# A change to a kernel

A Trainium2 kernel in Tile. Each change is traced through the code before it is run; then its result is given, and at the end why.

## The inputs

From the reference program:

~~~python
D_MODEL = 1024
BATCH = 1
SEQ = 256
DEPTH = 2
GRID_W = 64
CTX_LEN = 256
RET_HEADS = 4
RET_HD = 128
RET_W = RET_HEADS * RET_HD
RET_CHUNK = 128
RET_GN_EPS = 1e-5
NA_HEADS = 8
NA_HD = 64
NA_W = NA_HEADS * NA_HD
NA_KR_MAX = 8
NA_KC = 16
MIX_W = RET_W + NA_W
IN_W = 4 * RET_W + 3 * NA_W
RWKV_HD = 64
RWKV_HEADS = D_MODEL // RWKV_HD
DECAY_LORA = 64
AAA_LORA = 64
GATE_LORA = 160
RWKV_GN_EPS = 64e-5
FFN_HIDDEN = 2816
N_EXPERTS = 8
TOP_K = 2
EXPERT_HIDDEN = 3584
N_EVEN = (DEPTH + 1) // 2
N_ODD = DEPTH // 2
ROPE_BASE = 10000.0
NORM_EPS = 1e-6
F32 = jnp.float32
kernel_name = 'hybrid_retention_natten_rwkv7_moe_dit'
~~~

The reference program's inputs, by name, type and shape:

~~~text
x: float32 [1, 256, 1024]
c: float32 [1, 1024]
ctx: float32 [1, 256, 1024]
c_ctx: float32 [1024]
ada_w: float32 [2, 1024, 6144]
ada_b: float32 [2, 6144]
norm_mix_w: float32 [2, 1024]
norm_ffn_w: float32 [2, 1024]
ev_w_in: float32 [1, 1024, 3584]
ev_ret_decay_f: float32 [1, 4]
ev_ret_decay_b: float32 [1, 4]
ev_ret_gn_w: float32 [1, 512]
ev_na_qn_w: float32 [1, 64]
ev_na_kn_w: float32 [1, 64]
ev_na_rpb: float32 [1, 8, 15, 31]
ev_w_out: float32 [1, 1024, 1024]
ev_ffn_w13: float32 [1, 1024, 5632]
ev_ffn_w2: float32 [1, 2816, 1024]
od_mu: float32 [1, 6, 1024]
od_w_rkv: float32 [1, 3, 1024, 1024]
od_w0: float32 [1, 2, 1024]
od_w1: float32 [1, 2, 1024, 64]
od_w2: float32 [1, 2, 64, 1024]
od_a0: float32 [1, 2, 1024]
od_a1: float32 [1, 2, 1024, 64]
od_a2: float32 [1, 2, 64, 1024]
od_g1: float32 [1, 1024, 160]
od_g2: float32 [1, 160, 1024]
od_k_k: float32 [1, 1024]
od_k_a: float32 [1, 1024]
od_r_k: float32 [1, 1024]
od_ln_w: float32 [1, 1024]
od_ln_b: float32 [1, 1024]
od_w_o: float32 [1, 1024, 1024]
od_router: float32 [1, 1024, 8]
od_moe_w13: float32 [1, 8, 1024, 7168]
od_moe_w2: float32 [1, 8, 3584, 1024]
~~~

## The kernel

This version passes the check below. Parts that the changes do not touch are left out, as marked.

~~~python
from contextlib import ExitStack
import concourse.bass as bass
import concourse.tile as tile
from concourse import mybir
from concourse._compat import with_exitstack
F32 = mybir.dt.float32
F32R = mybir.dt.float32r
BF16 = mybir.dt.bfloat16
I32 = mybir.dt.int32
AF = mybir.ActivationFunctionType
ALU = mybir.AluOpType
AX = mybir.AxisListType
PSUM = bass.MemoryType.PSUM
D = 1024
KC = 8
ADA_PE = (4, 5, 6)
SOLVE_AT = 1
MERGE_AT = 4
NTOK = 512
LAT = 256
FFC = 22
NE = 8
EH = 3584
CH = 64
DECAY_C = 0.6065306597126334
LN2 = 0.6931471805599453
_VCOLS = [("ada_b0", 48), ("ada_b1", 48), ("nmw0", 8), ("nmw1", 8), ("nfw0", 8), ("nfw1", 8),
          ("gnw", 4), ("qnw", 1), ("knw", 1), ("mu", 48), ("w0", 16), ("a0", 16), ("k_k", 8), ("k_a", 8),
          ("r_k", 8), ("decf", 4), ("decb", 4)]
VOFF, NV = {}, 0
# ... lines 31 to 33 left out
_CCOLS = [("ident", 128), ("blkones", 128), ("iota", 128), ("tri", 128), ("mask", 256), ("reset", 512),
          ("iota8", 8), ("tokcol", 8)]
COFF, NC_A = {}, 0
# ... lines 37 to 39 left out
_BCOLS = [("perm", 128), ("cos", 256), ("sin", 256)]
BOFF, NC_B = {}, 0
# ... lines 42 to 45 left out
def body(ctx: ExitStack, tc: tile.TileContext, A, out, dbg=None):
    nc = tc.nc
    V, S, G, T = nc.vector, nc.scalar, nc.gpsimd, nc.tensor
    cp = ctx.enter_context(tc.tile_pool(name="cp", bufs=1))
    xcs, wps = ExitStack(), ExitStack()
    xcp = xcs.enter_context(tc.tile_pool(name="xcp", bufs=1, side="right"))
    wq = {}
    def open_weights(raw, w, **kw):
        wq["raw"], wq["w"] = raw, w
        wq["p"] = wps.enter_context(tc.tile_pool(name="wp", bufs=4, side="right", **kw))
    open_weights(3, 3)
    ps = ctx.enter_context(tc.tile_pool(name="ps", bufs=8, space=PSUM))
    def bank(name="bank"):
        return ps.tile([128, 512], F32, tag="bank", name=name)
    def dump(name, ap):
        if dbg and name in dbg:
            nc.sync.dma_start(dbg[name], ap)
    l0 = ExitStack()
    sp = l0.enter_context(tc.tile_pool(name="sp", bufs=1))
    sT = sp.tile([128, 2, D], F32, name="sT")
    nc.sync.dma_start(sT.rearrange("p a b -> p (a b)"),
                      bass.AP(tensor=A["cb"].tensor, offset=A["cb"].offset, ap=[[0, 128], [1, 2 * D]]))
    scol = sp.tile([128, KC, 2], F32, name="scol")
    nc.scalar.dma_start(scol, A["cbc"])
    vec = cp.tile([128, NV], F32, name="vec")
    nc.scalar.dma_start(vec, A["vec"])
    S.activation(sT, sT, AF.Silu)
    S.activation(scol, scol, AF.Silu)
    S.preload_act_table_set("natural_log_exp_and_others")
    cst = cp.tile([128, NC_A], F32, name="cst")
    def vcol(name, i=0, n=1):
        o = VOFF[name] + i
        return vec[:, o:o + n]
    def ccol(name, a=0, b=None):
        o = COFF[name]
        w = dict(_CCOLS)[name]
        return cst[:, o + a:o + (w if b is None else b)]
    ident = ccol("ident")
    blkones = ccol("blkones")
    ones = cp.tile([128, 128], F32, name="ones")
    V.memset(ones, 1.0)
    eps6 = cp.tile([128, 4], F32, name="eps6")
    V.memset(eps6[:, 0:1], 1e-6)
    V.memset(eps6[:, 1:2], 1e-5)
    V.memset(eps6[:, 2:3], 64e-5)
    V.memset(eps6[:, 3:4], 8.0 * LN2)
    xs = [cp.tile([128, KC, LAT], F32, name="xl"), xcp.tile([128, KC, LAT], F32, name="xc")]
    def load_raw(ap, n=2048):
        raw = wq.get("rp", wq["p"]).tile([128, 2048], F32, tag="raw", name="raw", bufs=wq["raw"])
        nc.sync.dma_start(raw[:, :n], ap)
        return raw
    def split(src, shape, tag, eng=None, bufs=None, pool=None, n=None):
        pool = pool or wq["p"]
        hi = pool.tile(shape, F32R, tag=tag + "h", name=tag + "h", bufs=bufs)
        lo = pool.tile(shape, F32R, tag=tag + "l", name=tag + "l", bufs=bufs)
        if n is not None:
            hi, lo = hi[:, :n], lo[:, :n]
        S.copy(hi, src)
        (eng or V).tensor_sub(lo, src, hi.bitcast(F32))
        return hi, lo
    def mm3(dst, ah, al, bh, bl, start, stop):
        T.matmul(dst, ah, bh, start=start, stop=False)
        T.matmul(dst, ah, bl, start=False, stop=False)
        T.matmul(dst, al, bh, start=False, stop=stop)
    late = []
    fill = {"ada": [], "n": -4}
    def run_late():
        while late:
            late.pop(0)()
    def ws_split(raw, j, kn=KC, eng=None):
        return split(raw[:, j * kn * 128:(j + 1) * kn * 128].rearrange("p (k m) -> p k m", k=kn), [128, kn, 128], "w",
                     bufs=wq["w"], eng=eng)
    def ws_linear(blocks, rhs, n, evac, per_block=2, kn=KC, eng=None, between=None, pre=()):
        m = 0
        for ap in blocks:
            if m >= len(pre):
                raw = load_raw(ap, per_block * kn * 128)
            for j in range(per_block):
                h, l = pre[m] if m < len(pre) else ws_split(raw, j, kn, eng)
                b = bank()
                for k in range(kn):
                    rh, rl = rhs(k)
                    mm3(b[:, :n], h[:, k], l[:, k], rh, rl, k == 0, k == kn - 1)
                    if k == kn // 2 - 1:
                        run_late()
                        if between:
                            between()
                r = evac(m, b)
                if r:
                    late.append(r)
                if between:
                    between()
                m += 1
    def spread_ada(every):
        def f():
            fill["n"] += 1
            if fill["n"] % every == 0 and fill["ada"]:
                ada_block(*fill["ada"].pop(0))
        return f
    mcol = {}
    for l in range(2):
        for s in range(2):
            mcol[l, s] = cp.tile([128, 48], F32, name=f"mcol{l}{s}")
    acol = {}
    def ada_block(l, b, ctx_too):
        raw = load_raw(A["ada"][l, b])
        for j in range(2):
            c = 2 * b + j
            for s in range(2):
                if s and not ctx_too:
                    continue
                scr = wq["p"].tile([128, D], BF16, tag="scr", name="scr", bufs=1)
                V.scalar_tensor_tensor(scr, raw[:, j * D:(j + 1) * D], 1.0, sT[:, s], op0=ALU.mult, op1=ALU.mult,
                                       accum_out=mcol[l, s][:, c:c + 1])
                V.tensor_add(mcol[l, s][:, c:c + 1], mcol[l, s][:, c:c + 1], vcol(f"ada_b{l}", c))
    def ada_block_pe(i):
        raw = load_raw(A["adac"][i]).rearrange("p (k m) -> p k m", k=KC)
        b = bank("ada")
        for j in range(2):
            for k in range(KC):
                T.matmul(b[:, 2 * j:2 * j + 2], raw[:, k, j * 128:(j + 1) * 128], scol[:, k], start=(k == 0),
                         stop=(k == KC - 1))
        c = 2 * ADA_PE[i]
        def add():
            for s in range(2):
                for j in range(2):
                    S.activation(mcol[0, s][:, c + j:c + j + 1], b[:, 2 * j + s:2 * j + s + 1], AF.Identity,
                                 bias=vcol("ada_b0", c + j))
        return add
    def mod_cols(l, s, which, dst):
        o = (3 * which + 1) * 8
        V.scalar_tensor_tensor(dst, mcol[l, s][:, o:o + KC], 1.0, vcol(("nmw" if which == 0 else "nfw") + str(l), 0, 8),
                               op0=ALU.add, op1=ALU.mult)
    def ssq_chunk(pool, b, k, n):
        sq = pool.tile([128, NTOK], F32, tag="tmp", name="sq", bufs=5)
        for s in range(n // LAT):
            S.activation(sq[:, s * LAT:(s + 1) * LAT], xs[s][:, k], AF.Square)
        return lambda: T.matmul(b[:, :n], ones, sq[:, :n], start=(k == 0), stop=(k == KC - 1))
    def rms_rstd(pool, n, b=None):
        if b is None:
            b = bank("ssq")
            for k in range(KC):
                ssq_chunk(pool, b, k, n)()
        rs = pool.tile([128, NTOK], F32, tag="rs", name="rs", bufs=1)
        S.activation(rs[:, :n], b[:, :n], AF.Ln, scale=1.0 / D, bias=eps6[:, 0:1])
        S.activation(rs[:, :n], rs[:, :n], AF.Exp, scale=-0.5)
        return rs
    def norm_mod(pool, l, which, n, hf=None, ssq=None, lo_eng=None, each=None):
        rs = rms_rstd(pool, n, ssq)
        ns = n // LAT
        al = [cp.tile([128, 8], F32, name=f"acol{l}{s}{which}") for s in range(ns)]
        sh = [mcol[l, s][:, 3 * which * 8:(3 * which + 1) * 8] for s in range(ns)]
        for s in range(ns):
            mod_cols(l, s, which, al[s])
        his, los = [], []
        for k in range(KC):
            t = pool.tile([128, NTOK], F32, tag="tmp", name="nt", bufs=5)
            for s in range(ns):
                V.scalar_tensor_tensor(t[:, s * LAT:(s + 1) * LAT], xs[s][:, k], al[s][:, k:k + 1],
                                       rs[:, s * LAT:(s + 1) * LAT], op0=ALU.mult, op1=ALU.mult)
            if hf is None:
                f = pool.tile([128, NTOK], F32, tag="tmp", name="nf", bufs=5)
                dst = [f[:, s * LAT:(s + 1) * LAT] for s in range(ns)]
            else:
                dst = hf(k)
            for s in range(ns):
                S.activation(dst[s], t[:, s * LAT:(s + 1) * LAT], AF.Identity,
                             bias=sh[s][:, k:k + 1])
            if hf is None:
                h, lo = split(f[:, :n], [128, n], "hx", bufs=9, pool=pool, eng=lo_eng and lo_eng(k))
                his.append(h)
                los.append(lo)
            if each:
                each(k)
        return his, los
    for b in range(8, 20):
        fill["ada"].append((0, b, True))
    adds = []
    def first_ada(q):
        for b in (q, 4 + q):
            if b in ADA_PE:
                adds.append(ada_block_pe(ADA_PE.index(b)))
            else:
                ada_block(0, b, True)
    hp = l0.enter_context(tc.tile_pool(name="hp", bufs=1))
    with tc.tile_pool(name="st", bufs=1) as wq["rp"]:
        wq["raw"] = 5
        first_ada(0)
        for s in range(2):
            nc.sync.dma_start(xs[s], A["xT"][s])
        ssq = bank("ssq")
        for k in range(KC):
            ssq_chunk(hp, ssq, k, NTOK)()
        for q in range(1, 4):
            first_ada(q)
        for f in adds:
            f()
        rp0 = wq.pop("rp")
        wq["raw"] = 3
        raw = load_raw(A["w_rq"][0])
        pre = [ws_split(raw, j, eng=G) for j in range(2)]
        wq["rp"] = rp0
        hh, hl = norm_mod(hp, 0, 0, NTOK, ssq=ssq, lo_eng=lambda k: G if k % 2 else V)
    del wq["rp"]
    wq["raw"] = 3
    at = ExitStack()
    ap_ = at.enter_context(tc.tile_pool(name="ap", bufs=1))
    cb = ap_.tile([128, NC_B], F32, name="cb")
    nc.scalar.dma_start(cb, A["cstb"])
    def bcol(name, a=0, b=None):
        o = BOFF[name]
        w = dict(_BCOLS)[name]
        return cb[:, o + a:o + (w if b is None else b)]
    def w2t(name):
        return ap_.tile([128, 512], F32, tag="w2", name=name, bufs=10)
    def w1t(name):
        return ap_.tile([128, LAT], F32, tag="w1", name=name, bufs=5)
    def c2t(name):
        return ap_.tile([128, 512], F32, tag="c2", name=name, bufs=17)
    hr = lambda k: (hh[k], hl[k])
    qk, sg, nqk, rv, nv = {}, {}, {}, {}, {}
    qnw8 = ap_.tile([128, 1], F32, name="qnw8")
    V.tensor_scalar(qnw8, vcol("qnw"), 0.125, None, op0=ALU.mult)
    def ev_rqk(which):
        def f(m, b):
# ... lines 271 to 275 left out
            def rest():
                pb = bank("rope")
                T.matmul(pb[:, :LAT], bcol("perm"), raw, start=True, stop=True)
                t2 = w1t("rt2")
                V.tensor_mul(t2, pb[:, :LAT], bcol("sin"))
                G.tensor_mul(raw, raw, bcol("cos"))
                G.tensor_add(d[:, :LAT], raw, t2)
            return rest
        return f
    def ev_rg(m, b):
        sg[m] = c2t("sg")
        S.activation(sg[m], b, AF.Silu)
    def ev_nqk(which):
        def f(m, b):
            sq = w2t("nsq")
            d = nqk[which, m] = c2t("nqk")
            S.activation(sq, b, AF.Square)
            def rest():
                sb = bank("nss")
                T.matmul(sb, blkones, sq, start=True, stop=True)
                S.activation(sq, sb, AF.Ln, scale=1.0 / 64, bias=eps6[:, 0:1])
                S.activation(sq, sq, AF.Exp, scale=-0.5)
                V.scalar_tensor_tensor(d, b, qnw8 if which == 0 else vcol("knw"), sq,
                                       op0=ALU.mult, op1=ALU.mult)
            return rest
        return f
    def tm_linear(name, dst, between=None):
        banks = [bank("tm") for _ in range(4)]
        for kh in range(2):
            raw = load_raw(A[name][kh])
            for kq in range(2):
                h, l = split(raw[:, kq * 1024:(kq + 1) * 1024].rearrange("p (k m) -> p k m", k=2),
                             [128, 2, 512], "w", bufs=wq["w"])
                for t in range(4):
                    for k2 in range(2):
                        k = kh * 4 + kq * 2 + k2
                        mm3(banks[t], hh[k][:, t * 128:(t + 1) * 128], hl[k][:, t * 128:(t + 1) * 128],
                            h[:, k2], l[:, k2], k == 0, k == KC - 1)
                run_late()
                if between:
                    between()
        for t in range(4):
            dst[t] = c2t("v")
            S.copy(dst[t], banks[t])
    def wblocks(name, a, b):
        return [A[name][i] for i in range(a, b)]
    ada2 = spread_ada(4)
    ws_linear(wblocks("w_rq", 0, 2), hr, NTOK, ev_rqk(0), between=ada2, pre=pre)
    nc.sync.dma_start(cst, A["cst"])
    lg = ap_.tile([128, 8], F32, name="lg")
    S.activation(lg[:, 0:4], vcol("decf", 0, 4), AF.Exp)
    S.activation(lg[:, 4:8], vcol("decb", 0, 4), AF.Exp)
    V.tensor_scalar(lg, lg, -1.0, None, op0=ALU.mult)
    tokdec = ap_.tile([128, 4, 2, 4], F32, name="tokdec")
    for i in range(4):
# ... lines 331 to 333 left out
    dmat = ap_.tile([128, 4, 512], F32, name="dmat")
# ... lines 335 to 338 left out
    for h in range(4):
# ... lines 340 to 344 left out
        G.tensor_add(dmat[:, h], e1, e2)
    ws_linear(wblocks("w_rk", 0, 2), hr, NTOK, ev_rqk(1), between=ada2)
    tm_linear("w_rv", rv, between=spread_ada(2))
    mix = {}
    def put_mix(j, f, eng=None):
        mix[j] = split(f, [128, NTOK], "hx", eng=eng or G, bufs=9, pool=hp)
    def retention(h):
# ... lines 352 to 387 left out
        mv = ap_.tile([128, 4, 2], F32, tag="mv", name="mv", bufs=2)
        for t4 in range(4):
            y = yr[:, t4]
            if t4 < 2:
                for i in range(2):
                    o = t4 * 256 + i * 128
                    V.scalar_tensor_tensor(y, cb2[:, o:o + 128], tokdec[:, 2 + i, t4, h:h + 1], y,
                                           op0=ALU.mult, op1=ALU.add)
            st6 = ap_.tile([128, 6], F32, tag="st6", name="st6", bufs=4)
            V.bn_stats(st6, y)
            V.bn_aggr(mv[:, t4], st6)
        rst = ap_.tile([128, 4], F32, tag="rst", name="rst", bufs=2)
        S.activation(rst, mv[:, :, 1], AF.Ln, bias=eps6[:, 1:2])
        S.activation(rst, rst, AF.Exp, scale=-0.5)
        for i in range(4):
            V.tensor_scalar(yr[:, i], yr[:, i], mv[:, i, 0:1], rst[:, i:i + 1], op0=ALU.subtract, op1=ALU.mult)
        yield
        yield
# ... lines 406 to 410 left out
    mf, live = {}, []
    def advance(gens):
        for g in list(gens):
            if next(g, 0) == 0:
                gens.remove(g)
    rets = [retention(h) for h in range(4)]
    tick = [0]
    def ret_tick():
        if tick[0] % 3 == 0 and rets:
            live.insert(0, rets.pop(0))
        tick[0] += 1
        advance(live)
    def ret_ada():
        ret_tick()
        ada2()
    ws_linear(wblocks("w_nq", 0, 2), hr, NTOK, ev_nqk(0), between=ret_ada)
    ws_linear(wblocks("w_nk", 0, 2), hr, NTOK, ev_nqk(1), between=ret_ada)
    ws_linear(wblocks("w_rg", 0, 2), hr, NTOK, ev_rg, between=ret_ada)
    tm_linear("w_nv", nv, between=ada2)
    while fill["ada"]:
        ada_block(*fill["ada"].pop(0))
    for h in range(4):
        V.tensor_mul(mf[h], mf[h], sg[h])
        put_mix(h, mf[h])
    obs = {}
    def attention(hp2, hh2, seg):
# ... lines 437 to 449 left out
        for qt in range(2):
# ... lines 451 to 454 left out
                V.tensor_add(sb[:, :LAT], sb[:, :LAT], bias[:, qt])
            mx = ap_.tile([128, 3], F32, tag="mx", name="mx", bufs=6)
            V.tensor_reduce(mx[:, 0:1], sb[:, :nk], axis=AX.X, op=ALU.max, negate=True)
            pe = w2t("pe")
            S.activation(pe[:, :nk], sb[:, :nk], AF.Exp, bias=mx[:, 0:1], accum_out=mx[:, 1:2])
            V.reciprocal(mx[:, 2:3], mx[:, 1:2])
            V.tensor_scalar(pe[:, :nk], pe[:, :nk], mx[:, 2:3], None, op0=ALU.mult)
            pes.append(pe)
        yield
        pt = ap_.tile([128, 4, LAT], F32, tag="pt", name="pt", bufs=2)
        for qt in range(2):
            tb = bank("pT")
            for kt2 in range(nkt):
                T.transpose(tb[:, kt2 * 128:(kt2 + 1) * 128], pes[qt][:, kt2 * 128:(kt2 + 1) * 128], ident)
            S.copy(pt[:, :nkt, qt * 128:(qt + 1) * 128], tb[:, :nk].rearrange("p (a b) -> p a b", a=nkt))
        yield
        for kt2 in range(nkt):
            T.matmul(ob[rows, :LAT], nv[(k0 // 128) + kt2][:, vcols], pt[:, kt2], start=(kt2 == 0),
                     stop=(kt2 == nkt - 1))
        if hh2 == 1:
            if seg == 0:
                obs["f", hp2] = w2t("mfn")
            f = obs["f", hp2]
            S.copy(f[:, seg * LAT:(seg + 1) * LAT], ob[:, :LAT])
            if seg == 1:
                put_mix(4 + hp2, f, eng=V if hp2 == 3 else None)
    def residual(l, gate, n, ssq=None):
        def f(m, b):
            for s in range(n // LAT):
                c = slice(s * LAT, (s + 1) * LAT)
                g = mcol[l, s][:, gate * 8 + m:gate * 8 + m + 1]
                V.scalar_tensor_tensor(xs[s][:, m], b[:, c], g, xs[s][:, m], op0=ALU.mult, op1=ALU.add)
            if ssq:
                return ssq_chunk(ssq[0], ssq[1], m, n)
        return f
    atts = [attention(hp2, hh2, seg) for hp2 in range(4) for hh2 in range(2) for seg in range(2)]
    def att_tick():
        if atts:
            live.insert(0, atts.pop(0))
        advance(live)
    for i in range(4):
        att_tick()
    ws_linear(wblocks("w_outa", 0, 2), lambda k: mix[k], NTOK, residual(0, 2, NTOK), per_block=4, kn=4,
              between=att_tick)
    while live or atts:
        att_tick()
    ssq = bank("ssq")
    ws_linear(wblocks("w_outb", 0, 2), lambda k: mix[4 + k], NTOK, residual(0, 2, NTOK, (hp, ssq)), per_block=4, kn=4)
    run_late()
    dump("x1", xs[0])
    at.close()
    hh, hl = norm_mod(hp, 0, 1, NTOK, ssq=ssq)
    fp = l0.enter_context(tc.tile_pool(name="fp", bufs=1))
    m0 = 0
    abl = [(0, b, True) for b in range(20, 24)] + [(1, b, b < 8) for b in range(24)]
    for gi, gk in enumerate((8, 8, 6)):
        hid = []
        for j in range(gk):
            pair = []
            ws_linear([A["w13"][m0 + j]], hr, NTOK, lambda m, b: pair.append(b))
            s = fp.tile([128, NTOK], F32, tag="fs", name="fs", bufs=3)
            S.activation(s, pair[0], AF.Silu)
            V.tensor_mul(s, s, pair[1])
            hid.append(split(s, [128, NTOK], "hid", eng=G, bufs=11, pool=fp))
            for i in range(2 if j % 4 == 1 else 1):
                if abl:
                    ada_block(*abl.pop(0))
        if gi == 2:
            ssq = bank("ssq")
        ws_linear([A[f"w2_{gi}"][b] for b in range(4)], lambda k: hid[k], NTOK,
                  residual(0, 5, NTOK, (hp, ssq) if gi == 2 else None), kn=gk)
        m0 += gk
    assert not abl
    run_late()
    l0.close()
    wps.close()
    open_weights(3, 4, reuse_waits="tile")
    NP, NG = 2, 4
    HR = [slice(0, 64), slice(64, 128)]
    masks = ccol("mask").rearrange("p (z k t) -> p z k t", z=2, k=2)
    l1 = ExitStack()
    q1 = l1.enter_context(tc.tile_pool(name="q1", bufs=1))
    dp = l1.enter_context(tc.tile_pool(name="dp", bufs=1, space=bass.MemoryType.DRAM))
    sgg = q1.tile([128, 2, LAT], F32, name="sgg")
    coef = q1.tile([128, 2, KC, 2], F32, name="coef")
    one_m_ka = q1.tile([128, 8], F32, name="omka")
    V.tensor_scalar(one_m_ka, vcol("k_a", 0, 8), -1.0, 1.0, op0=ALU.mult, op1=ALU.add)
    O_XA, O_TK, O_M, O_SK, O_R, W_CTX, W_LAT = 0, 1024, 2048, 2560, 3584, 2560, 4096
    drec = [dp.tile([128, 8, W_LAT], F32, name=f"drec{z}") for z in range(2)]
    dk = [dp.tile([128, NTOK], F32, name=f"dk{p}") for p in range(KC)]
    dkk = [dp.tile([128, NTOK], F32, name=f"dkk{p}") for p in range(KC)]
    dsa = [[dp.tile([128, 2, NTOK], F32, name=f"dsa{p}{z}") for z in range(2)] for p in range(KC)]
    dv = [dp.tile([128, 2, KC, 64], F32, name=f"dv{t}") for t in range(4)]
    pa = ExitStack()
    pp = pa.enter_context(tc.tile_pool(name="pp", bufs=1))
    ph = ExitStack()
    hpp = ph.enter_context(tc.tile_pool(name="hpp", bufs=1))
    def xtile(name):
        return hpp.tile([128, NTOK], F32, tag="tmp", name=name, bufs=5)
    hpad = hpp.tile([128, KC, 2, LAT + 2], F32, name="hpad")
    for s in range(2):
        G.memset(hpad[:, :, s, 0:1], 0.0)
        G.memset(hpad[:, :, s, LAT + 1:LAT + 2], 0.0)
    xx = hpp.tile([128, KC, NTOK], F32, name="xx")
    hv = [hpad[:, k, :, 1:LAT + 1] for k in range(KC)]
    def mixed(s, k, n, tag, bufs, pool, eng=None):
        f = xtile("xf")
        if n == NTOK:
            V.scalar_tensor_tensor(f.rearrange("p (s t) -> p s t", s=2), xx[:, k].rearrange("p (s t) -> p s t", s=2),
                                   vcol("mu", s * 8 + k), hv[k], op0=ALU.mult, op1=ALU.add)
        else:
            V.scalar_tensor_tensor(f[:, :n], xx[:, k, :n], vcol("mu", s * 8 + k), hpad[:, k, 0, 1:LAT + 1],
                                   op0=ALU.mult, op1=ALU.add)
        return split(f[:, :n], [128, n], tag, eng=eng or (G if k % 3 else V), bufs=bufs, pool=pool)
    def k_outer(ap, s, nm, n):
        raw = load_raw(ap, nm * 1024)
        ws = [split(raw[:, j * 1024:(j + 1) * 1024].rearrange("p (k m) -> p k m", k=KC), [128, KC, 128], "w",
                    bufs=wq["w"]) for j in range(nm)]
        bs = [bank("ko") for _ in range(nm)]
        for k in range(KC):
            rh, rl = mixed(s, k, n, f"xs{n}", 3, hpp)
            for (h, l), b in zip(ws, bs):
                mm3(b[:, :n], h[:, k], l[:, k], rh, rl, k == 0, k == KC - 1)
        return bs
    def stage(name):
        return hpp.tile([128, NTOK], F32, tag="stg", name=name, bufs=4)
    lora = hpp.tile([128, 2, NTOK], F32, name="lora")
    def ev_k(m, b):
        kf = stage("kf")
        S.copy(kf, b)
        nc.scalar.dma_start(dk[m], kf)
        kr, sq = stage("kr"), stage("sq")
        S.activation(kr, b, AF.Copy, scale=vcol("k_k", m))
        S.activation(sq, kr, AF.Square)
        def rest():
            b2 = bank("kss")
            T.matmul(b2, blkones, sq, start=True, stop=True)
            V.tensor_scalar(sq, b2, 1e-24, None, op0=ALU.max)
            S.activation(sq, sq, AF.Ln, scale=65536.0)
            S.activation(sq, sq, AF.Exp, scale=-0.5, bias=eps6[:, 3:4])
            V.tensor_mul(kr, kr, sq)
            nc.sync.dma_start(dkk[m], kr)
        return rest
    ws4 = []
    for b in range(2):
        raw = load_raw(A["wk"][b])
        ws4 += [ws_split(raw, j) for j in range(2)]
    kb = [bank("kb") for _ in range(4)]
    xk = []
    def k_chunk(k):
        t = xtile("xt").rearrange("p (s t) -> p s t", s=2)
        G.tensor_add(t, hpad[:, k, :, 0:LAT], hpad[:, k, :, 2:LAT + 2])
        V.scalar_tensor_tensor(xx[:, k].rearrange("p (s t) -> p s t", s=2), t, 0.5, hv[k], op0=ALU.mult,
                               op1=ALU.subtract)
        xk.append(mixed(1, k, NTOK, "xa", 8, pp, eng=V))
        for (h, l), b in zip(ws4, kb):
            mm3(b, h[:, k], l[:, k], xk[k][0], xk[k][1], k == 0, k == KC - 1)
    norm_mod(hpp, 1, 0, NTOK, hf=lambda k: [hpad[:, k, s, 1:LAT + 1] for s in range(2)], ssq=ssq, each=k_chunk)
    late.extend([ev_k(m, kb[m]) for m in range(4)])
    ws_linear(wblocks("wk", 2, 4), lambda k: xk[k], NTOK, lambda m, b: ev_k(4 + m, b))
    run_late()
    b, = k_outer(A["lora1"][0], 3, 1, NTOK)
    S.activation(lora[:, 0], b, AF.Tanh)
    b, = k_outer(A["lora1"][1], 4, 1, NTOK)
    S.copy(lora[:, 1], b)
    lo2 = load_raw(A["lora2"]).rearrange("p (a d) -> p a d", a=2)
    for p in range(KC):
        for z in range(2):
            r = slice(z * 64, z * 64 + 64)
            for i, nm in ((0, "w0"), (1, "a0")):
                b = bank("l2")
                T.matmul(b, lo2[r, i, p * 128:(p + 1) * 128], lora[r, i], start=True, stop=True)
                t = stage("sga")
                S.activation(t, b, AF.Sigmoid, bias=vcol(nm, z * 8 + p))
                nc.scalar.dma_start(dsa[p][z][:, i], t)
    bs = k_outer(A["g1"], 5, 2, LAT)
    for m in range(2):
        S.activation(sgg[:, m], bs[m][:, :LAT], AF.Sigmoid)
    xr = [mixed(0, k, LAT, "xr", 8, pp) for k in range(KC)]
    xv = [mixed(2, k, NTOK, "xa", 8, pp) for k in range(KC)]
    ph.close()
    wps.close()
    xcs.close()
    open_weights(2, 2, reuse_waits="tile")
    rw = ExitStack()
    rp = rw.enter_context(tc.tile_pool(name="rp", bufs=1, reuse_waits="tile"))
    M = rp.tile([128, 2, 8, NP, CH], F32, name="M")
    Mt = rp.tile([128, 2, 8, NP, CH], F32, name="Mt")
    G.memset(M, 0.0)
    def ft(name):
        return rp.tile([128, NTOK], F32, tag="f", name=name, bufs=14)
    rts = {}
    def r_proj(g):
        def ev(m, b):
            rts[2 * g + m] = rp.tile([128, LAT], F32, tag="rT", name="rT", bufs=3)
            S.copy(rts[2 * g + m], b[:, :LAT])
        ws_linear(wblocks("wr", g, g + 1), lambda k: xr[k], LAT, ev)
    def v_proj():
        for g in range(NG):
            raw = load_raw(A["wv"][g])
            ws = [split(raw[:, i * 1024:(i + 1) * 1024].rearrange("p (k m) -> p k m", k=4), [128, 4, 256], "w",
                        eng=G, bufs=wq["w"]) for i in range(2)]
            for t in range(4):
                b = bank("vp")
                for k in range(KC):
                    h, l = ws[k // 4]
                    mm3(b[:, :256], xv[k][0][:, t * 128:(t + 1) * 128], xv[k][1][:, t * 128:(t + 1) * 128],
                        h[:, k % 4], l[:, k % 4], k == 0, k == KC - 1)
                f = ft("vf")[:, :256].rearrange("p (h a i) -> p h a i", h=2, a=NP)
                S.copy(f, b[:, :256].rearrange("p (a h i) -> p h a i", h=2, a=NP))
                nc.scalar.dma_start(dv[t][:, :, g * NP:(g + 1) * NP], f)
    ch3 = lambda a: a.rearrange("p (c t) -> p c t", t=CH)
    bon = {}
    def stage_fetch(p, z, d):
        if z == 0:
            d["kr"], d["kT"] = ft("kr"), ft("kT")
            nc.sync.dma_start(d["kr"], dkk[p])
            nc.sync.dma_start(d["kT"], dk[p])
        d["sgw"], d["al"] = ft("sgw"), ft("al")
        nc.sync.dma_start(d["sgw"], dsa[p][z][:, 0])
        nc.sync.dma_start(d["al"], dsa[p][z][:, 1])
    def stage_decay(p, z, d):
        kr, kT, sgw, al = d["kr"], d["kT"], d["sgw"], d["al"]
        Lc = ft("Lc")
        V.tensor_tensor_scan(Lc, ccol("reset"), sgw, 0.0, op0=ALU.mult, op1=ALU.add)
        lc3 = ch3(Lc)
        S.activation(PC[:, z, :, p], lc3[:, :, CH - 1], AF.Exp, scale=-DECAY_C)
# ... lines 682 to 695 left out
    def stage_features(p, z, d):
        kr, al, kd, PI, PA, rT = d["kr"], d["al"], d["kd"], d["PI"], d["PA"], rts[p]
        XR = d["XR"] = rp.tile([128, 8 * 2 * CH + LAT], F32, tag="XR", name="XR", bufs=3)
        XA = d["XA"] = XR[:, :1024].rearrange("p (c h t) -> p c h t", c=8, h=2)
        R = d["R"] = XR[:, 1024:].rearrange("p (c t) -> p c t", c=4)
        BK = d["BK"] = rp.tile([128, 8, 2, CH], F32, tag="BK", name="BK", bufs=2)
        for h in range(2):
            V.scalar_tensor_tensor(XA[HR[h], :, h], ch3(kr[HR[h]]), -1.0, ch3(PA[HR[h]]), op0=ALU.mult,
                                   op1=ALU.mult)
        for h in range(2):
            V.tensor_mul(BK[HR[h], :, h], ch3(al[HR[h]]), ch3(PI[HR[h]]))
# ... lines 707 to 722 left out
        TK = d["TK"] = rp.tile([128, 8, 128], F32, tag="TK", name="TK", bufs=2)
# ... lines 724 to 728 left out
    def stage_scores(p, z, d, gd):
        pl, XA, bx = p % NP, d["XA"], d["bx"]
        if "Ld" not in gd:
            gd["Lt"] = rp.tile([128, 8, NP, CH], F32, tag="Lt", name="Lt", bufs=1)
            gd["Ld"] = rp.tile([128, 2, 8, NP, CH], F32, tag="Ld", name="Ld", bufs=1)
            gd["Lo"] = rp.tile([128, 8, NP, 32], F32, tag="Lo", name="Lo", bufs=2)
        dst = gd["Lt"][:, :, pl] if z == 0 else gd["Ld"][:, 1, :, pl]
        SK = rp.tile([128, 4, 2, CH], F32, tag="SK", name="SK", bufs=2)
        q4 = lambda a: a.rearrange("p (c t) -> p c t", c=4)
        m = lambda k, r: masks[r, z, k:k + 1].to_broadcast([r.stop - r.start, 4, CH])
        al = slice(0, 128)
        bl = [b.rearrange("p (c a t) -> p c a t", c=4, a=2) for b in d["bl"]]
# ... lines 741 to 756 left out
        if z == 0:
            bon[p] = rp.tile([128, LAT], F32, tag="bon", name="bon", bufs=2)
            S.copy(bon[p], kd[:, :LAT])
        else:
            bo = bon.pop(p)
            G.tensor_add(bo, bo, kd[:, :LAT])
            V.scalar_tensor_tensor(bo, bo, vcol("r_k", p), rts[p], op0=ALU.mult, op1=ALU.mult)
            cb = bank("coef")
            for t in range(2):
# ... lines 766 to 772 left out
    def bounce(g, d):
        Ld = d["Ld"]
        dN = dp.tile([128, 1024], F32, tag="dN", name="dN", bufs=2)
        d["dM"] = dp.tile([128, 1024], F32, tag="dM", name="dM", bufs=2)
# ... lines 777 to 783 left out
        un = d["un"] = rp.tile([128, 32, 32], F32, tag="un", name="un", bufs=1)
        nc.sync.dma_start(un.rearrange("p a b -> p (a b)"), dN)
    def solve(g, d):
        un = d["un"]
        um = rp.tile([128, 32, 32], F32, tag="um", name="um", bufs=1)
        ut = rp.tile([128, 256], F32, tag="ut", name="ut", bufs=1)
# ... lines 790 to 798 left out
    def merge(g, d):
# ... lines 800 to 809 left out
        r2 = [slice(h * 64 + 32, h * 64 + 64) for h in range(2)]
        cl = lambda a: a.rearrange("p c a t -> p (c a) t")
        for z in range(2):
            wb, tb = bank("W"), bank("T2")
# ... lines 814 to 839 left out
    PC = q1.tile([128, 2, 8, KC], F32, name="PC")
    pieces = [(p, z) for p in range(KC) for z in range(2)]
    NPC = len(pieces)
    ds, gds = {}, {g: {} for g in range(NG)}
    def at(i, f, *more):
        if 0 <= i < NPC:
            f(*pieces[i], ds[i], *more)
    def fetch(i):
        if i < NPC:
            ds[i] = dict(kr=ds[i - 1]["kr"], kT=ds[i - 1]["kT"]) if i % 2 else {}
            at(i, stage_fetch)
# ... lines 851 to 853 left out
    PG = 2 * NP
    for i in range(NPC + 1):
        if i % PG == 0 and i < NPC:
            r_proj(i // PG)
        fetch(i + 2)
# ... lines 859 to 864 left out
        for off, f in ((SOLVE_AT, solve), (MERGE_AT, merge)):
            j = i - off
            if j > 0 and j % PG == 0 and j < NPC:
                f(j // PG - 1, gds[j // PG - 1])
    for off, f in ((SOLVE_AT, solve), (MERGE_AT, merge)):
        for g in range(NG):
            if (g + 1) * PG + off > NPC and g < NG - 1:
                f(g, gds[g])
    solve(NG - 1, gds[NG - 1])
# ... lines 874 to 878 left out
    ogp = ctx.enter_context(tc.tile_pool(name="ogp", bufs=1, side="right"))
    og = ogp.tile([128, KC, LAT], F32, name="og")
    rc = ExitStack()
    rp = rc.enter_context(tc.tile_pool(name="rq", bufs=1, reuse_waits="tile"))
    HW = KC * CH
    def cs(c):
        return slice(c * CH, (c + 1) * CH)
    g2s = rp.tile([128, 2, D], F32, name="g2s")
    nc.sync.dma_start(g2s.rearrange("p a d -> p (a d)"), A["g2"])
    gs = rp.tile([128, KC, LAT], F32, name="gs")
# ... lines 889 to 895 left out
    def load_step(n):
# ... lines 897 to 899 left out
        for z in range(2):
            r = rp.tile([128, W_LAT], F32, tag=f"rec{z}", name="rec", bufs=2)
            w = W_CTX if seg else W_LAT
            nc.sync.dma_start(r[:, :w], drec[z][:, cg[z], :w])
            UV = rp.tile([128, 2, KC, 64], F32, tag=f"UV{z}", name="UV", bufs=2)
# ... lines 905 to 909 left out
    St = [rp.tile([128, KC, 64], F32, tag=f"St{z}", name="St", bufs=2) for z in range(2)]
    Y = rp.tile([128, 2, KC, 2, 64], F32, name="Y")
# ... lines 912 to 917 left out
    for n in range(8):
# ... lines 919 to 922 left out
        X = [rp.tile([128, HW], F32, tag=f"X{z}", name="X", bufs=1) for z in range(2)]
# ... lines 924 to 937 left out
        for z in range(2):
            r, UV, c = cur[z]
            if n < 7:
# ... lines 941 to 944 left out
                tmp = rp.tile([128, KC, 64], F32, tag=f"tmp{z}", name="tmp", bufs=1)
# ... lines 946 to 949 left out
                Sn = rp.tile([128, KC, 64], F32, tag=f"St{z}", name="Sn", bufs=2)
# ... lines 951 to 971 left out
    NR = 2
    W = NR * 128
    for g in range(KC // NR):
        gp = slice(g * NR, (g + 1) * NR)
        n8 = 2 * NR
        def rt4(name):
            return rp.tile([128, 2, NR, 2, 64], F32, tag="rd", name=name, bufs=4)
        lnt = rp.tile([128, 2, NR, 2, 64], F32, tag="lnt", name="lnt", bufs=2)
# ... lines 980 to 982 left out
        vt = rp.tile([128, 2, 2, NR, 64], F32, tag="vt", name="vt", bufs=2)
# ... lines 984 to 986 left out
        mu = rp.tile([128, 3, 2, NR, 2], F32, tag="mu", name="mu", bufs=2)
        fl = lambda a: a.rearrange("p t a h -> p (t a h)")
        y3 = lambda a: a.rearrange("p t a h i -> p (t a h) i")
        yw = lambda a: a.rearrange("p t a h i -> p t (a h i)")
        col = lambda a: fl(a).rearrange("p (a b) -> p a b", b=1).to_broadcast([128, 2 * n8, 64])
        for t in range(2):
            V.tensor_reduce(mu[:, 0, t].rearrange("p a h -> p (a h)"),
                            Y[:, t, gp].rearrange("p a h i -> p (a h) i"), axis=AX.X, op=ALU.add)
        V.tensor_scalar(fl(mu[:, 0]), fl(mu[:, 0]), 1.0 / 64, None, op0=ALU.mult)
        for t in range(2):
            V.tensor_sub(yn[:, t].rearrange("p a h i -> p (a h) i"), Y[:, t, gp].rearrange("p a h i -> p (a h) i"),
# ... lines 998 to 1004 left out
        V.tensor_mul(y3(yn), y3(yn), col(mu[:, 2]))
        for j, op in ((0, ALU.mult), (1, ALU.add)):
            V.tensor_tensor(yw(yn), yw(yn), lnt[:, j].rearrange("p b h i -> p (b h i)").rearrange(
                "p (a w) -> p a w", a=1).to_broadcast([128, 2, W]), op=op)
# ... lines 1009 to 1025 left out
    oxp = ox.enter_context(tc.tile_pool(name="oxp", bufs=1))
    ogs = [split(og[:, k], [128, LAT], "og", eng=G, bufs=KC, pool=oxp) for k in range(KC)]
    ws_linear(wblocks("wo", 0, 4), lambda k: ogs[k], LAT, residual(1, 2, LAT))
    dump("x3", xs[0])
    ox.close()
    me = ExitStack()
    mp = me.enter_context(tc.tile_pool(name="mp", bufs=1))
    hf = mp.tile([128, KC, LAT], F32, name="hf")
    norm_mod(mp, 1, 1, LAT, hf=lambda k: [hf[:, k]])
    rt = mp.tile([128, KC, NE], F32, name="rt")
    nc.scalar.dma_start(rt, A["router"])
    hth = mp.tile([128, 2, D], F32R, name="hth")
    htl = mp.tile([128, 2, D], F32R, name="htl")
# ... lines 1039 to 1046 left out
    sel = mp.tile([128, 2, NE], F32, name="sel")
    gate = mp.tile([128, 2, NE], F32, name="gate")
    rank = mp.tile([128, 2, NE], F32, name="rank")
    iota8 = ccol("iota8")
    for t in range(2):
# ... lines 1052 to 1054 left out
        w = mp.tile([128, 8, NE], F32, tag="rw", name="rw", bufs=2)
        s1 = mp.tile([128, 8], F32, tag="rs1", name="rs1", bufs=2)
        V.tensor_copy(w[:, 0], b[:, :NE])
        for r in range(2):
            lgt = w[:, 0] if r == 0 else w[:, 4]
            V.tensor_reduce(s1[:, r:r + 1], lgt, axis=AX.X, op=ALU.max)
            V.tensor_scalar(w[:, 1], lgt, s1[:, r:r + 1], -100.0, op0=ALU.is_equal, op1=ALU.mult)
            V.tensor_add(w[:, 1], w[:, 1], iota8)
            V.tensor_reduce(s1[:, 2:3], w[:, 1], axis=AX.X, op=ALU.min)
            V.tensor_scalar(w[:, 2 + r], w[:, 1], s1[:, 2:3], None, op0=ALU.is_equal)
            if r == 0:
                V.scalar_tensor_tensor(w[:, 4], w[:, 2], -3.0e38, w[:, 0], op0=ALU.mult, op1=ALU.add)
        V.tensor_add(sel[:, t], w[:, 2], w[:, 3])
        V.tensor_sub(s1[:, 3:4], s1[:, 1:2], s1[:, 0:1])
# ... lines 1069 to 1071 left out
        V.tensor_mul(s1[:, 7:8], s1[:, 6:7], s1[:, 4:5])
        V.tensor_scalar(gate[:, t], w[:, 2], s1[:, 6:7], None, op0=ALU.mult)
        V.scalar_tensor_tensor(gate[:, t], w[:, 3], s1[:, 7:8], gate[:, t], op0=ALU.mult, op1=ALU.add)
    cnt = mp.tile([128, NE + 1], F32, name="cnt")
    cnti = mp.tile([128, 1], I32, name="cnti")
# ... lines 1077 to 1085 left out
    acc = mp.tile([128, KC, LAT], F32, name="acc")
    def experts(blk):
# ... lines 1088 to 1090 left out
        def gather(e):
            oh = mp.tile([128, 2, 128], F32R, tag="oh", name="oh", bufs=2)
            og = mp.tile([128, 2, 128], F32, tag="og", name="og", bufs=2)
            for t in range(2):
                V.tensor_scalar(oh[:, t], ccol("iota"), rank[:, t, e:e + 1], sel[:, t, e:e + 1], op0=ALU.is_equal,
                                op1=ALU.mult)
                V.tensor_scalar(og[:, t], ccol("iota"), rank[:, t, e:e + 1], gate[:, t, e:e + 1], op0=ALU.is_equal,
                                op1=ALU.mult)
            xg = []
            for src in (hth, htl):
                x = mp.tile([128, KC, 128], F32R, tag="xg", name="xg", bufs=4)
# ... lines 1102 to 1113 left out
            ogT = mp.tile([128, LAT], F32, tag="ogT", name="ogT", bufs=2)
            S.copy(ogT, b[:, :LAT])
            prepped[e] = (xg[0], xg[1], ogT)
        def up(e, j):
# ... lines 1118 to 1127 left out
            s = mp.tile([128, 256], F32, tag="es", name="es", bufs=3)
# ... lines 1129 to 1131 left out
        def down(e, j):
            s = gus.pop((e, j))
            b = bank("hT")
            for i in range(2):
                T.transpose(b[:, i * 128:(i + 1) * 128], s[:, i * 128:(i + 1) * 128], ident)
            hidh = mp.tile([128, 2, 128], F32R, tag="hidh", name="hidh", bufs=3)
            hidl = mp.tile([128, 2, 128], F32R, tag="hidl", name="hidl", bufs=3)
# ... lines 1139 to 1145 left out
            for i in range(2):
                h, l = split(raw[:, i * 1024:(i + 1) * 1024].rearrange("p (k m) -> p k m", k=2),
                             [128, 2, 512], "w", bufs=wq["w"])
                for n in range(2):
                    mm3(yb[n], hidh[:, i], hidl[:, i], h[:, n], l[:, n], j == 0 and i == 0, j == 13 and i == 1)
            if j == 13:
                ye = mp.tile([128, D], F32, tag="ye", name="ye", bufs=2)
# ... lines 1153 to 1155 left out
        def scatter(e):
            ye, ogT = ybs.pop(e), prepped[e][2]
            for q in range(4):
                b = bank("sc")
                for i in range(2):
                    m = 2 * q + i
                    T.matmul(b[:, i * LAT:(i + 1) * LAT], ye[:, m * 128:(m + 1) * 128], ogT, start=True, stop=True)
                dst = acc[:, 2 * q:2 * q + 2].rearrange("p a b -> p (a b)")
                if e == 0 and blk == 0:
                    V.tensor_copy(dst, b)
                else:
                    V.tensor_add(dst, dst, b)
# ... lines 1168 to 1170 left out
        for n, (e, j) in enumerate(steps):
            if n + 1 < len(steps):
                up(*steps[n + 1])
            down(e, j)
            if j == 9 and e + 1 < NE:
                gather(e + 1)
            if j == 1 and e:
                scatter(e - 1)
        scatter(NE - 1)
# ... lines 1180 to 1183 left out
    for m in range(KC):
        V.scalar_tensor_tensor(acc[:, m], acc[:, m], mcol[1, 0][:, 40 + m:41 + m], xs[0][:, m], op0=ALU.mult,
                               op1=ALU.add)
    for q in range(2):
# ... lines 1188 to 1190 left out
def _consts():
# ... lines 1192 to 1195 left out
    def put(name, a):
        ca[:, COFF[name]:COFF[name] + a.shape[1]] = a
# ... lines 1198 to 1208 left out
    def putb(name, a):
        cb[:, BOFF[name]:BOFF[name] + a.shape[1]] = a
# ... lines 1211 to 1227 left out
    diff = tt[None, None].astype(f) - st
    lay = lambda a: a.transpose(1, 0, 2).reshape(128, 512).astype(f)
    cd = np.ascontiguousarray(np.stack([lay(np.maximum(diff, 0)), lay(np.maximum(-diff, 0)), lay(diff >= 0),
                                        lay(diff <= 0)]))
    return ca, cb, cd
def prep(inp):
# ... lines 1234 to 1236 left out
    C = np.ascontiguousarray
    o = {}
    xx = np.concatenate([g["x"][0], g["ctx"][0]], axis=0)
    o["xT"] = C(xx.reshape(2, LAT, KC, 128).transpose(0, 3, 2, 1))
    o["cb"] = C(np.stack([g["c"][0], g["c_ctx"]]))
    o["ada"] = C(g["ada_w"].transpose(0, 2, 1).reshape(2, 24, 2, 128, D).transpose(0, 1, 3, 2, 4).reshape(2, 24, 128, 2048))
    o["adac"] = C(g["ada_w"][0].reshape(KC, 128, 24, 256)[:, :, ADA_PE].transpose(2, 1, 0, 3).reshape(-1, 128, 2048))
    o["cbc"] = C(o["cb"].reshape(2, KC, 128).transpose(2, 1, 0))
    col = lambda v: np.asarray(v).reshape(-1, 128).T
    two = lambda v: np.concatenate([v, v])[:, None]
    bc = lambda v: np.broadcast_to(v, (128, 4))
    parts = [col(g["ada_b"][0]), col(g["ada_b"][1]), col(g["norm_mix_w"][0]), col(g["norm_mix_w"][1]),
             col(g["norm_ffn_w"][0]), col(g["norm_ffn_w"][1]), col(g["ev_ret_gn_w"][0]), two(g["ev_na_qn_w"][0]),
# ... lines 1250 to 1253 left out
    def ws(w, pb=2):
        k = w.shape[0] // 128
        n = w.shape[1] // (128 * pb)
        return C(w.reshape(k, 128, n, pb, 128).transpose(2, 1, 3, 0, 4).reshape(n, 128, pb * k * 128))
    def tm(w):
        n = w.shape[0] // 512
        return C(w.reshape(n, 4, 128, 512).transpose(0, 2, 1, 3).reshape(n, 128, 2048))
# ... lines 1261 to 1280 left out
    rkv = g["od_w_rkv"][0]
    o["wr"], o["wk"] = ws(rkv[0]), ws(rkv[1])
    o["wv"] = C(rkv[2].reshape(KC, 128, 4, 256).transpose(2, 1, 0, 3).reshape(4, 128, 2048))
    zr = lambda w: w.transpose(1, 0, 2).reshape(D, 128)
    o["lora1"] = C(np.stack([ws(zr(g["od_w1"][0]), 1)[0], ws(zr(g["od_a1"][0]), 1)[0]]))
    o["lora2"] = C(np.stack([g["od_w2"][0].reshape(128, D), g["od_a2"][0].reshape(128, D)], axis=1).reshape(128, 2 * D))
# ... lines 1287 to 1296 left out
def kernel(**inputs):
# ... lines 1298 to 1302 left out
    A = {n: nc.dram_tensor("in_" + n, a.shape, mybir.dt.from_np(a.dtype), kind="ExternalInput").ap()
         for n, a in arrays.items()}
    out = nc.dram_tensor("out_0", (128, KC, LAT), F32, kind="ExternalOutput").ap()
# ... lines 1306 to 1311 left out
~~~

## The check

Each version is built for the chip and then run in the instruction-level simulator with its race detector on. The run must end, and the outputs must be finite and agree with the reference within bounds. A version can fail by a data race, a semaphore race, a deadlock, NaN or inf, wrong values, a read of memory that it has not written, or a refusal by the build. The simulator fills memory that was never written with NaN and refuses most reads of bytes that still belong to an earlier tile. Tile gives a tile its slot at its first write; tiles of one tag take their slots in the order in which the code first writes them, while other ready work may be reordered; a deadlock over slots is found when the kernel is built.

## Change 1, to the kernel above

~~~diff
--- before.py
+++ after.py
@@ -110,8 +110,11 @@
     late = []
     fill = {"ada": [], "n": -4}
     def run_late():
+        if late:
+            late.pop(0)()
+    def flush_late():
         while late:
-            late.pop(0)()
+            run_late()
     def ws_split(raw, j, kn=KC, eng=None):
         return split(raw[:, j * kn * 128:(j + 1) * kn * 128].rearrange("p (k m) -> p k m", k=kn), [128, kn, 128], "w",
                      bufs=wq["w"], eng=eng)
@@ -130,6 +133,7 @@
                         run_late()
                         if between:
                             between()
+                run_late()
                 r = evac(m, b)
                 if r:
                     late.append(r)
@@ -215,8 +219,10 @@
                 h, lo = split(f[:, :n], [128, n], "hx", bufs=9, pool=pool, eng=lo_eng and lo_eng(k))
                 his.append(h)
                 los.append(lo)
-            if each:
-                each(k)
+            if each and k:
+                each(k - 1)
+        if each:
+            each(KC - 1)
         return his, los
     for b in range(8, 20):
         fill["ada"].append((0, b, True))
@@ -500,7 +506,7 @@
         att_tick()
     ssq = bank("ssq")
     ws_linear(wblocks("w_outb", 0, 2), lambda k: mix[4 + k], NTOK, residual(0, 2, NTOK, (hp, ssq)), per_block=4, kn=4)
-    run_late()
+    flush_late()
     dump("x1", xs[0])
     at.close()
     hh, hl = norm_mod(hp, 0, 1, NTOK, ssq=ssq)
@@ -525,7 +531,7 @@
                   residual(0, 5, NTOK, (hp, ssq) if gi == 2 else None), kn=gk)
         m0 += gk
     assert not abl
-    run_late()
+    flush_late()
     l0.close()
     wps.close()
     open_weights(3, 4, reuse_waits="tile")
@@ -575,12 +581,14 @@
             rh, rl = mixed(s, k, n, f"xs{n}", 3, hpp)
             for (h, l), b in zip(ws, bs):
                 mm3(b[:, :n], h[:, k], l[:, k], rh, rl, k == 0, k == KC - 1)
+            if k % 4 == 3:
+                run_late()
         return bs
     def stage(name):
         return hpp.tile([128, NTOK], F32, tag="stg", name=name, bufs=4)
     lora = hpp.tile([128, 2, NTOK], F32, name="lora")
     def ev_k(m, b):
-        kf = stage("kf")
+        kf = xtile("kf")
         S.copy(kf, b)
         nc.scalar.dma_start(dk[m], kf)
         kr, sq = stage("kr"), stage("sq")
@@ -602,18 +610,19 @@
     kb = [bank("kb") for _ in range(4)]
     xk = []
     def k_chunk(k):
-        t = xtile("xt").rearrange("p (s t) -> p s t", s=2)
-        G.tensor_add(t, hpad[:, k, :, 0:LAT], hpad[:, k, :, 2:LAT + 2])
-        V.scalar_tensor_tensor(xx[:, k].rearrange("p (s t) -> p s t", s=2), t, 0.5, hv[k], op0=ALU.mult,
-                               op1=ALU.subtract)
+        x2 = xx[:, k].rearrange("p (s t) -> p s t", s=2)
+        G.tensor_add(x2, hpad[:, k, :, 0:LAT], hpad[:, k, :, 2:LAT + 2])
+        V.scalar_tensor_tensor(x2, x2, 0.5, hv[k], op0=ALU.mult, op1=ALU.subtract)
         xk.append(mixed(1, k, NTOK, "xa", 8, pp, eng=V))
         for (h, l), b in zip(ws4, kb):
             mm3(b, h[:, k], l[:, k], xk[k][0], xk[k][1], k == 0, k == KC - 1)
     norm_mod(hpp, 1, 0, NTOK, hf=lambda k: [hpad[:, k, s, 1:LAT + 1] for s in range(2)], ssq=ssq, each=k_chunk)
-    late.extend([ev_k(m, kb[m]) for m in range(4)])
-    ws_linear(wblocks("wk", 2, 4), lambda k: xk[k], NTOK, lambda m, b: ev_k(4 + m, b))
-    run_late()
+    def ev_later(m, b):
+        return lambda: late.insert(1, ev_k(m, b))
+    late.extend([ev_later(m, kb[m]) for m in range(4)])
+    ws_linear(wblocks("wk", 2, 4), lambda k: xk[k], NTOK, lambda m, b: ev_later(4 + m, b))
     b, = k_outer(A["lora1"][0], 3, 1, NTOK)
+    flush_late()
     S.activation(lora[:, 0], b, AF.Tanh)
     b, = k_outer(A["lora1"][1], 4, 1, NTOK)
     S.copy(lora[:, 1], b)
~~~

### Trace

1. The diff, hunk by hunk.
- `run_late` now pops one closure; new `flush_late` drains `late`.
- `ws_linear`: a second `run_late()` before `evac(m, b)`; affects the order of "bank" and pool allocations.
- `norm_mod`: `each` lags one chunk; touches tags "tmp" (5), "xa" (8), `hpad`, `xx`, `kb`.
- Two `run_late()` become `flush_late()` (after `w_outb`, after the FFN).
- `k_outer`: `run_late()` at k=3 and k=7.
- `ev_k`: `kf` moves from tag "stg" (4 slots) to "tmp" (5 slots).
- `k_chunk`: the temporary `xt` goes; `xx[:, k]` is written in place.
- `ev_later` defers `ev_k` itself; `late.insert(1, ...)` queues its `rest`; `flush_late()` follows the first `k_outer`. Touches PSUM tag "bank" (8 slots), "stg", `dk`, `dkk`.
No semaphore is written by hand.

2. Layer 0: does popping one closure leave anything behind? Each block appends at most one closure, and the next block's middle `run_late()` pops it. `late` holds at most one entry, so the added call finds it empty. `tm_linear` pops the leftover of `w_rk` at its first `kq`. The leftover of `w_nq` goes into `w_nk`, and that of `w_nk` into `w_rg`. The ssq closures return a matmul object and do not refill `late`. Both `flush_late()` calls equal the old drain. Layer 0 emits the same order.

3. `norm_mod` lag. `k_chunk(k-1)` reads `hpad[:, k-1]`, written by `S.activation(dst[s], ...)` one trip earlier; `each(KC - 1)` covers k=7; k=0 is skipped inside the loop and run at k=1. "tmp" tiles `nt` and `xf` are read right after their write, so the slots recycle. All eight chunks run once, in order, with `k == 0` and `k == KC - 1` flags intact.

4. In-place `xx`. `G.tensor_add(x2, ...)` writes `xx[:, k]` as [128,2,256] from SBUF only, legal for GpSimd. The Vector op reads and writes exactly the same elements, with a second tensor `hv[k]` starting at partition 0. Value: 0.5·(left+right) − h, as before. Tile orders the GpSimd write before the Vector read on tile `xx`.

5. The queue in the `wk` linear. `late` starts as [L0,L1,L2,L3], Lm = `ev_later(m, kb[m])`. `late.pop(0)` happens first, then `ev_k` runs, then `insert(1, Rm)`. `wblocks("wk", 2, 4)` gives 2 blocks × `per_block=2` = 4 banks b4..b7, each with two `run_late()` calls (k=3, end).
- m=0: middle runs L0 → [L1,R0,L2,L3]; end runs L1 → [R0,R1,L2,L3]; append L4.
- m=1: middle R0; end R1 → [L2,L3,L4]; append L5.
- m=2: middle L2 → [L3,R2,L4,L5]; end L3 → [R2,R3,L4,L5]; append L6.
- m=3: middle R2; end R3 → [L4,L5,L6]; append L7.
- first `k_outer`: k=3 runs L4 → [L5,R4,L6,L7]; k=7 runs L5 → [R4,R5,L6,L7].
- flush: R4, R5, L6 → [L7,R6], L7 → [R6,R7], R6, R7.
All eight `ev_k` and eight `rest` run; index `4 + m` is bound per call through `ev_later`'s arguments.

6. Does "stg" deadlock? Each `ev_k` takes two tiles (`kr`, `sq`), released after `rest`. The sequence is always two L then two R: L0,L1 hold 4 of 4; R0,R1 free them before L2 writes. The same holds for (2,3), (4,5), (6,7). L2's `kr` waits for a slot that R0 or R1 frees, and both are earlier in the code. Never more than four are live.

7. Do the 8 PSUM slots suffice? `ev_k` makes all reads of `b` at once (`S.copy(kf, b)`, `S.activation(kr, b, ...)`); `rest` does not read `b`. Live banks at each first write:
- `ssq` is read out by `rms_rstd` before the chunks. kb0..3 live: 4.
- b4: 5. L0, L1 free kb0, kb1: {kb2,kb3,b4}.
- b5: 4; kss0, kss1 in passing: 5.
- b6: 5; L2, L3 free kb2, kb3: {b4,b5,b6}.
- b7: 4; kss2, kss3 in passing.
- ko: {b4..b7,ko} = 5; L4, L5 free b4, b5.
- flush: {b6,b7,ko} plus kss: 4.
The peak is 5 of 8 with slots taken from a free pool.

8. The stricter question: if slots were handed out in ring order, would tile n wait on a tile n−8 that is read later in the code? Number from kb0=1..kb3=4, b4=5, b5=6, kss0=7, kss1=8, b6=9, b7=10, kss2=11, kss3=12, ko=13, kss4=14, kss5=15, kss6=16, kss7=17, second ko=18.
- 9 needs kb0 and 10 needs kb1: freed by L0, L1. 11 needs kb2, 12 needs kb3: freed by L2, L3.
- 13 (ko, first written at k=0) needs b4, whose reader L4 stands at k=3 of that same `k_outer`.
L4 is ScalarE reads of b4, finished by then on TensorE. It needs a "tmp" slot for `kf` and "stg" slots freed by R2, all independent of ko, except through `xf` tiles: `xf` k=0..2 are consumed by `split` into "xs512" (3 slots), and `xf` k=3 needs the slot of k=0, freed by the first ko matmuls. `S.copy(hi, src)` for k=3 stands before L4's `S.copy(kf, b)` on ScalarE. In a strict ring kept in code order this would close a cycle. Tile, however, takes slots from the free pool at first write and may reorder ready work; at ko's first write only b4..b7 are held and the kss tiles are released by `V.tensor_scalar(sq, b2, ...)`. The passing `ev_nqk` and `ssq` usage cannot settle it, but `ssq = bank("ssq")` stays live across 8 further `bank()` calls in `w_outb` (2 blocks × 4) plus more in `w2_2`, with its later matmuls after the eighth: ssq is first written in the middle of block 1 and read after block 7, so only 6 later tiles; that count does not test the ring. `yb` gives a better test: `yb[n]` accumulates over j=0..13 while each `down` calls `bank("hT")`, 14 tiles, though the line allocating `yb` is left out. The free-pool count of step 7 decides: a slot is available for ko.

9. "tmp" with `kf`. Inside `k_outer`, `kf` sits between `xf` tiles; it is released after `nc.scalar.dma_start(dk[m], kf)`, which depends only on its copy. At most `xf` 3, `kf`4, and the next `xf` tiles are live, and none waits on later code. No pool grows: both tags are [128,512] fp32 with unchanged `bufs`.

10. PSUM accumulation. The kss matmul uses `start=True` in the middle of another group, but in its own [128,512] tile, a whole bank. The Trainium skill, "PSUM — Partial Sum Buffer", states that a first matmul clears bits only in the bank holding its output, so open groups b5, b7 and ko are untouched. `b` of the first `k_outer` is read by the Tanh after the flush and is still live.

11. Lifetimes. `flush_late()` empties `late` before `ph.close()`; the later `k_outer` calls find it empty. `dk[0..7]` and `dkk[0..7]` are all written before `stage_fetch` reads them. Later `ws_linear` calls use `r_proj`'s `ev` and `residual(1, 2, LAT)`, which return nothing.

12. Weighing. No fault is certain. The riskiest new access is ko's slot while b4..b7 are still unread, a possible build deadlock only under ring allocation; `V.tensor_scalar(sq, b2, 1e-24, ...)` in R2/R3 frees banks beforehand, leaving 5 of 8 in use. "stg" is exactly full at 4, closed by `late.insert(1, ...)` pairing. The version is expected to pass.

Verdict before the run: it passes the check (chance of passing: 77 in 100).

### Result

The version passed the check.

## Why change 1 passed

A near version deadlocked:

~~~text
DeadlockException: Deadlock detected!
Tile kr_5824 (needed by I-5826, InstActivation from kernel.py::595) is waiting for a slot of tag 'stg' of pool 'hpp' (bufs=4); all of that tag's slots are held by kr_5748, kr_5798, sq_5749, sq_5799.
Tile xs512h_5940 (needed by I-5942, InstTensorCopy from kernel.py::103) is waiting for a slot of tag 'xs512h' (without tag= or offset=, a tile's tag is its name) of pool 'hpp' (bufs=3); all of that tag's slots are held by xs512h_5913, xs512h_5922, xs512h_5931.
[cut]
~~~

From that version to this one:

~~~diff
--- before.py
+++ after.py
@@ -618,8 +618,8 @@
             mm3(b, h[:, k], l[:, k], xk[k][0], xk[k][1], k == 0, k == KC - 1)
     norm_mod(hpp, 1, 0, NTOK, hf=lambda k: [hpad[:, k, s, 1:LAT + 1] for s in range(2)], ssq=ssq, each=k_chunk)
-    def ev_first(m):
-        return lambda: late.insert(1, ev_k(m, kb[m]))
-    late.extend([ev_first(m) for m in range(4)])
-    ws_linear(wblocks("wk", 2, 4), lambda k: xk[k], NTOK, lambda m, b: ev_k(4 + m, b))
+    def ev_later(m, b):
+        return lambda: late.insert(1, ev_k(m, b))
+    late.extend([ev_later(m, kb[m]) for m in range(4)])
+    ws_linear(wblocks("wk", 2, 4), lambda k: xk[k], NTOK, lambda m, b: ev_later(4 + m, b))
     b, = k_outer(A["lora1"][0], 3, 1, NTOK)
     flush_late()
~~~

The tightest resource is tag "stg": 4 slots, with `kr` and `sq` held from each `ev_k` until its `rest`. `lambda m, b: ev_later(4 + m, b)` sends all eight evacuations through `late`. With `late.insert(1, ...)` the order is then always two `ev_k` and their two `rest`, so each new `kr` waits only on earlier code.

The near version calls `ev_k(4 + m, b)` at once. Its code order is `ev_k` 0, 1, 4, `rest` 0, 1, `ev_k` 5, 2, 3, 6, `rest` 2, 3, `ev_k` 7, with `rest` 4 only inside `k_outer`. At one id per tile and instruction, the gaps 50, 26 and 89 (5748, 5798, 5824, 5913) match chunks 4, 5, 2 and the first `xs512h`. The code order gives the same state: once `rest` 0 and 1 have freed their tiles, chunks 4 and 5 fill "stg" and kr_5824, chunk 2, is the next tile of the tag.

The deciding rule is Tile's, stated in the check: tiles of one tag are first written in code order. `bank("kss")` of `rest` 4 must follow that of `rest` 2, which needs chunk 2's `sq`, which needs a slot that only `rest` 4 or 5 frees. `bank("ko")` stands behind the same `kss`, so three `xs512h` tiles are never consumed and xs512h_5940 waits. That deadlock is found at build time and gives no program.

On a chip. No chip run of this version is shown, and a pass in the simulator leaves that open.

The trace in hindsight. Steps 5 and 6 decided it; the queue and the 4-of-4 "stg" count recompute correctly.

Step 8 is false in "`xf` k=3 needs the slot of k=0": `xf` is in "tmp" (5 slots); the tiles needing the k=0 slots are the "xs512h" and "xs512l" pair (3 each). Step 8 is also wrong in "plus more in `w2_2`": the `ssq` of `w_outb` is read out by `norm_mod(hp, 0, 1, NTOK, ssq=ssq)` before the FFN, and `w2_2` fills a new tile made under `if gi == 2`.

Step 12 ranked the `ko` bank first and credited `late.insert(1, ...)` alone for "stg". The near version also has that insert and deadlocked on "stg"; `ev_later(4 + m, b)` is needed too.

The pass settles step 8's doubt this far: the build does not deadlock over the slot of `ko`. It does not show whether b4 is still unread at that point, since ready work may be reordered. Step 8's `yb` argument rested on left-out lines.

To carry over. When deferred closures are requeued in a Tile kernel, write out the resulting code order and count the live tiles of each tag against `bufs`. Where a tile must wait for a release later in the code, check whether the releasing closure first-writes a tile of another tag (here "bank") that is ordered behind work needing the waiting tile.
